# Building the table of tokens per item slot with one-hot matmuls on the chip instead of a scatter through DRAM

A Trainium2 kernel in raw Bass, reviewed for correctness before it was run.

## The reference

~~~python
import math
import jax
import jax.numpy as jnp
from jax import lax
import numpy as np
D_MODEL = 1024
BATCH = 1
SEQ = 256
DEPTH = 2
HEAD_DIM = 64
N_HEADS_GDN = 6
N_HEADS_DSW = 6
N_HEADS_SB = 4
D_GDN = N_HEADS_GDN * HEAD_DIM
D_DSW = N_HEADS_DSW * HEAD_DIM
D_SB = N_HEADS_SB * HEAD_DIM
D_MIX = D_GDN + D_DSW + D_SB
CONV_WIDTH = 4
GDN_CHUNK = 64
DSW_CONFIGS = ((128, 1), (512, 4), (2048, 16))
SB_BLOCK = 128
D_FF = 2816
N_EXPERTS = 8
TOP_K = 2
MOE_D_FF = 3584
PLE_DIM = 256
N_DENSE = (DEPTH + 1) // 2
N_MOE = DEPTH // 2
RMS_EPS = 1e-6
IN_SPLITS = (D_GDN,) * 4 + (N_HEADS_GDN,) * 2 + (D_DSW,) * 3 + (D_SB,) * 3
D_IN = 4 * D_GDN + 2 * N_HEADS_GDN + 3 * D_DSW + 3 * D_SB
kernel_name = 'hybrid_gdn_dilated_stickbreaking_moe'
F32 = jnp.float32
def rms_norm(x, w):
    xf = x.astype(F32)
    y = xf * lax.rsqrt(jnp.mean(xf * xf, axis=-1, keepdims=True) + RMS_EPS)
    return (y * w.astype(F32)).astype(x.dtype)
def l2_normalize(x):
    xf = x.astype(F32)
    return xf * lax.rsqrt(jnp.sum(xf * xf, axis=-1, keepdims=True) + RMS_EPS)
def to_heads(t, n_heads):
    b, s, _ = t.shape
    return t.reshape(b, s, n_heads, -1).transpose(0, 2, 1, 3)
def from_heads(t):
    b, h, s, d = t.shape
    return t.transpose(0, 2, 1, 3).reshape(b, s, h * d)
def causal_depthwise_conv(x, w):
    c = x.shape[-1]
    y = lax.conv_general_dilated(
        x, w.astype(x.dtype)[:, None, :], window_strides=(1,),
        padding=[(CONV_WIDTH - 1, 0)], dimension_numbers=('NWC', 'WIO', 'NWC'),
        feature_group_count=c)
    return jax.nn.silu(y)
def gated_delta_rule(q, k, v, g, beta):
    b, h, s, dk = q.shape
    dv = v.shape[-1]
    c = GDN_CHUNK
    n = s // c
    def chunks(t):
        t = t.astype(F32).reshape(b, h, n, c, *t.shape[3:])
        return jnp.moveaxis(t, 2, 0)
    q = chunks(q) * (dk ** -0.5)
    k, v, g, beta = chunks(k), chunks(v), chunks(g), chunks(beta)
    G = jnp.cumsum(g, axis=-1)
    idx = jnp.arange(c)
    causal = idx[:, None] >= idx[None, :]
    strict = idx[:, None] > idx[None, :]
    decay = jnp.exp(jnp.where(causal, G[..., :, None] - G[..., None, :], -jnp.inf))
    kk = jnp.einsum('nbhid,nbhjd->nbhij', k, k)
    tri = jnp.where(strict, beta[..., :, None] * kk * decay, 0.0) + jnp.eye(c, dtype=F32)
    rhs = jnp.concatenate([v * beta[..., None], k * (beta * jnp.exp(G))[..., None]], axis=-1)
    sol = lax.linalg.triangular_solve(tri, rhs, left_side=True, lower=True, unit_diagonal=True)
    u, w = sol[..., :dv], sol[..., dv:]
    qk = jnp.einsum('nbhid,nbhjd->nbhij', q, k) * decay
    q_dec = q * jnp.exp(G)[..., None]
    k_dec = k * jnp.exp(G[..., -1:] - G)[..., None]
    g_tot = jnp.exp(G[..., -1])[..., None, None]
    def step(state, xs):
        u_n, w_n, qk_n, q_n, k_n, gt_n = xs
        v_new = u_n - jnp.einsum('bhcd,bhde->bhce', w_n, state)
        o_n = jnp.einsum('bhcd,bhde->bhce', q_n, state) + jnp.einsum('bhij,bhje->bhie', qk_n, v_new)
        state = state * gt_n + jnp.einsum('bhcd,bhce->bhde', k_n, v_new)
        return state, o_n
    s0 = jnp.zeros((b, h, dk, dv), F32)
    _, o = lax.scan(step, s0, (u, w, qk, q_dec, k_dec, g_tot))
    return jnp.moveaxis(o, 0, 2).reshape(b, h, s, dv)
def gdn_mixer(q, k, v, z, a, bl, conv_w, a_log, dt_bias, norm_w):
    qkv = causal_depthwise_conv(jnp.concatenate([q, k, v], axis=-1), conv_w)
    q, k, v = jnp.split(qkv, 3, axis=-1)
    q = l2_normalize(to_heads(q, N_HEADS_GDN))
    k = l2_normalize(to_heads(k, N_HEADS_GDN))
    v = to_heads(v, N_HEADS_GDN)
    g = -jnp.exp(a_log.astype(F32)) * jax.nn.softplus(a.astype(F32) + dt_bias.astype(F32))
    beta = jax.nn.sigmoid(bl.astype(F32))
    o = gated_delta_rule(q, k, v, g.transpose(0, 2, 1), beta.transpose(0, 2, 1))
    o = from_heads(rms_norm(o, norm_w))
    return (o * jax.nn.silu(z.astype(F32))).astype(z.dtype)
def alibi_slopes(n):
    return 2.0 ** (-8.0 * (jnp.arange(n, dtype=F32) + 1.0) / n)
def dilated_window_attention(q, k, v, slopes, window, dilation):
    b, h, s, d = q.shape
    r = dilation
    span = window // dilation
    blk = span
    L = s // r
    nb = -(-L // blk)
    lp = nb * blk
    def sub(t):
        t = t.reshape(b, h, L, r, d).transpose(0, 1, 3, 2, 4)
        t = jnp.pad(t, ((0, 0), (0, 0), (0, 0), (0, lp - L), (0, 0)))
        return t.reshape(b, h, r, nb, blk, d)
    def with_prev(t):
        prev = jnp.pad(t[:, :, :, :-1], ((0, 0), (0, 0), (0, 0), (1, 0), (0, 0), (0, 0)))
        return jnp.concatenate([prev, t], axis=4)
    qb = sub(q)
    kc, vc = with_prev(sub(k)), with_prev(sub(v))
    scores = jnp.einsum('bhrnqd,bhrnkd->bhrnqk', qb, kc).astype(F32) * (d ** -0.5)
    qi = jnp.arange(blk)[:, None]
    ki = jnp.arange(2 * blk)[None, :]
    dist = qi - ki + blk
    n_idx = jnp.arange(nb)[:, None, None]
    valid = (dist >= 0) & (dist <= span) & (n_idx * blk + ki - blk >= 0)
    bias = -slopes[:, None, None, None, None] * (dist * r).astype(F32)
    scores = jnp.where(valid, scores + bias, -jnp.inf)
    m = jnp.max(scores, axis=-1, keepdims=True)
    e = jnp.exp(scores - m)
    den = jnp.sum(e, axis=-1, keepdims=True)
    o = jnp.einsum('bhrnqk,bhrnkd->bhrnqd', e, vc.astype(F32)) / den
    lse = (m + jnp.log(den))[..., 0]
    def unsub(t):
        t = t.reshape(b, h, r, lp, *t.shape[5:])[:, :, :, :L]
        t = jnp.moveaxis(t, 2, 3)
        return t.reshape(b, h, s, *t.shape[4:])
    return unsub(o), unsub(lse)
def dsw_mixer(q, k, v):
    slopes = alibi_slopes(N_HEADS_DSW)
    outs = []
    lses = []
    for window, dilation in DSW_CONFIGS:
        o_c, lse_c = dilated_window_attention(q, k, v, slopes, window, dilation)
        outs.append(o_c)
        lses.append(lse_c)
    wts = jax.nn.softmax(jnp.stack(lses, axis=0), axis=0)
    return jnp.sum(wts[..., None] * jnp.stack(outs, axis=0), axis=0)
def stick_breaking_attention(q, k, v):
    b, h, s, d = q.shape
    nb = s // SB_BLOCK
    kf = k.astype(F32)
    vf = v.astype(F32)
    qb = jnp.moveaxis(q.astype(F32).reshape(b, h, nb, SB_BLOCK, d), 2, 0) * (d ** -0.5)
    key_pos = jnp.arange(s)
    def block(args):
        q_blk, start = args
        z = jnp.einsum('bhqd,bhkd->bhqk', q_blk, kf)
        t = start + jnp.arange(SB_BLOCK)
        before = key_pos[None, :] < t[:, None]
        log_keep = jnp.where(before, jax.nn.log_sigmoid(-z), 0.0)
        suffix = lax.cumsum(log_keep, axis=3, reverse=True) - log_keep
        a = jnp.where(before, jnp.exp(jax.nn.log_sigmoid(z) + suffix), 0.0)
        return jnp.einsum('bhqk,bhkd->bhqd', a, vf)
    o = lax.map(block, (qb, jnp.arange(nb) * SB_BLOCK))
    return jnp.moveaxis(o, 0, 2).reshape(b, h, s, d)
def token_mixers(hn, w_in, conv_w, a_log, dt_bias, gdn_norm_w, dsw_norm_w, sb_norm_w, w_out):
    proj = hn @ w_in
    cuts = [int(c) for c in np.cumsum(IN_SPLITS)[:-1]]
    (gq, gk, gv, gz, ga, gb, dq, dk, dv, sq, sk, sv) = jnp.split(proj, cuts, axis=-1)
    o_gdn = gdn_mixer(gq, gk, gv, gz, ga, gb, conv_w, a_log, dt_bias, gdn_norm_w)
    o_dsw = dsw_mixer(to_heads(dq, N_HEADS_DSW), to_heads(dk, N_HEADS_DSW), to_heads(dv, N_HEADS_DSW))
    o_dsw = from_heads(rms_norm(o_dsw, dsw_norm_w))
    o_sb = stick_breaking_attention(to_heads(sq, N_HEADS_SB), to_heads(sk, N_HEADS_SB), to_heads(sv, N_HEADS_SB))
    o_sb = from_heads(rms_norm(o_sb, sb_norm_w))
    o = jnp.concatenate([o_gdn.astype(hn.dtype), o_dsw.astype(hn.dtype), o_sb.astype(hn.dtype)], axis=-1)
    return o @ w_out
def swiglu(x, w1, w3, w2):
    return (jax.nn.silu(x @ w1) * (x @ w3)) @ w2
def moe_swiglu(x, router_w, w1, w3, w2):
    logits = (x @ router_w).astype(F32)
    top_val, top_idx = lax.top_k(logits, TOP_K)
    top_w = jax.nn.softmax(top_val, axis=-1)
    gates = jnp.sum(jax.nn.one_hot(top_idx, N_EXPERTS, dtype=F32) * top_w[..., None], axis=-2)
    y = jnp.zeros(x.shape, F32)
    for e in range(N_EXPERTS):
        y = y + gates[..., e:e + 1] * swiglu(x, w1[e], w3[e], w2[e]).astype(F32)
    return y.astype(x.dtype)
def setup_inputs(seed: int = 0) -> dict:
    key = jax.random.key(seed)
    ks = jax.random.split(key, 24)
    def nrm(k, shape, scale):
        return scale * jax.random.normal(k, shape, F32)
    dt = jnp.exp(jax.random.uniform(ks[6], (DEPTH, N_HEADS_GDN), F32, math.log(1e-3), math.log(1e-1)))
    return {
        'x': nrm(ks[0], (BATCH, SEQ, D_MODEL), 1.0),
        'p': nrm(ks[1], (DEPTH, BATCH, SEQ, PLE_DIM), 1.0),
        'attn_norm_w': 1.0 + nrm(ks[2], (DEPTH, D_MODEL), 0.02),
        'w_in': nrm(ks[3], (DEPTH, D_MODEL, D_IN), D_MODEL ** -0.5),
        'conv_w': nrm(ks[4], (DEPTH, CONV_WIDTH, 3 * D_GDN), CONV_WIDTH ** -0.5),
        'a_log': jnp.log(jax.random.uniform(ks[5], (DEPTH, N_HEADS_GDN), F32, 1.0, 16.0)),
        'dt_bias': dt + jnp.log(-jnp.expm1(-dt)),
        'gdn_norm_w': 1.0 + nrm(ks[7], (DEPTH, HEAD_DIM), 0.02),
        'dsw_norm_w': 1.0 + nrm(ks[8], (DEPTH, HEAD_DIM), 0.02),
        'sb_norm_w': 1.0 + nrm(ks[9], (DEPTH, HEAD_DIM), 0.02),
        'w_out': nrm(ks[10], (DEPTH, D_MIX, D_MODEL), D_MIX ** -0.5),
        'ffn_norm_w': 1.0 + nrm(ks[11], (DEPTH, D_MODEL), 0.02),
        'ffn_w1': nrm(ks[12], (N_DENSE, D_MODEL, D_FF), D_MODEL ** -0.5),
        'ffn_w3': nrm(ks[13], (N_DENSE, D_MODEL, D_FF), D_MODEL ** -0.5),
        'ffn_w2': nrm(ks[14], (N_DENSE, D_FF, D_MODEL), D_FF ** -0.5),
        'router_w': nrm(ks[15], (N_MOE, D_MODEL, N_EXPERTS), D_MODEL ** -0.5),
        'moe_w1': nrm(ks[16], (N_MOE, N_EXPERTS, D_MODEL, MOE_D_FF), D_MODEL ** -0.5),
        'moe_w3': nrm(ks[17], (N_MOE, N_EXPERTS, D_MODEL, MOE_D_FF), D_MODEL ** -0.5),
        'moe_w2': nrm(ks[18], (N_MOE, N_EXPERTS, MOE_D_FF, D_MODEL), MOE_D_FF ** -0.5),
        'ple_proj': nrm(ks[19], (DEPTH, PLE_DIM, D_MODEL), PLE_DIM ** -0.5),
        'ple_norm_w': 1.0 + nrm(ks[20], (DEPTH, D_MODEL), 0.02),
        'ple_gate': nrm(ks[21], (DEPTH, D_MODEL, D_MODEL), D_MODEL ** -0.5),
        'final_norm_w': 1.0 + nrm(ks[22], (D_MODEL,), 0.02),
    }
def reference(x, p, attn_norm_w, w_in, conv_w, a_log, dt_bias, gdn_norm_w, dsw_norm_w,
              sb_norm_w, w_out, ffn_norm_w, ffn_w1, ffn_w3, ffn_w2, router_w, moe_w1,
              moe_w3, moe_w2, ple_proj, ple_norm_w, ple_gate, final_norm_w):
    h = x
    for i in range(DEPTH):
        hn = rms_norm(h, attn_norm_w[i])
        h = h + token_mixers(hn, w_in[i], conv_w[i], a_log[i], dt_bias[i], gdn_norm_w[i],
                             dsw_norm_w[i], sb_norm_w[i], w_out[i])
        hn = rms_norm(h, ffn_norm_w[i])
        j = i // 2
        if i % 2 == 0:
            h = h + swiglu(hn, ffn_w1[j], ffn_w3[j], ffn_w2[j])
        else:
            h = h + moe_swiglu(hn, router_w[j], moe_w1[j], moe_w3[j], moe_w2[j])
        gate = jax.nn.sigmoid(rms_norm(h, ple_norm_w[i]) @ ple_gate[i])
        h = h + (p[i] @ ple_proj[i]) * gate
    return rms_norm(h, final_norm_w)
_drawn_inputs = setup_inputs
def setup_inputs(seed=0):
    import zlib
    import numpy as np
    out = dict(_drawn_inputs(seed))
    spreads = {}
    factors = {'gdn_norm_w': 18.714,
     'dsw_norm_w': 8.245,
     'sb_norm_w': 9.881,
     'ple_norm_w': 200.0,
     'final_norm_w': 22.621,
     'ffn_norm_w': 4.719}
    for name, (base, spread) in spreads.items():
        noise = np.random.default_rng([zlib.crc32(name.encode()), seed]).standard_normal(out[name].shape)
        drawn = base * np.exp(spread * noise) if base else spread * noise
        out[name] = jnp.asarray(drawn.astype(out[name].dtype))
    for name, factor in factors.items():
        out[name] = (out[name] * factor).astype(out[name].dtype)
    return out
~~~

## The kernel before

This version passed the check below.

Parts that the change does not touch are left out, as marked.

~~~python
from contextlib import ExitStack
import numpy as np
import concourse.bass as bass
from concourse import mybir
ALU = mybir.AluOpType
ACT = mybir.ActivationFunctionType
F32 = mybir.dt.float32
F32R = mybir.dt.float32r
I32 = mybir.dt.int32
AX_X = mybir.AxisListType.X
P = 128
T, D = 256, 1024
NB = T // P
KC = D // P
DEPTH = 2
HD = 64
HG, HW, HS = 6, 6, 4
DG, DW, DS = HG * HD, HW * HD, HS * HD
CONV = 4
FF = 2816
NF = FF // P
NE, TOPK, MFF = 8, 2, 3584
NJ = MFF // 512
PLE = 256
EPS = 1e-6
SCALE = HD ** -0.5
SLOPES = [2.0 ** (-8.0 * (i + 1.0) / HW) for i in range(HW)]
WINDOWS = ((128, 1), (512, 4), (2048, 16))
FAR = -1e30
HALF = P // 2
NS = 5
NBIG = NE - NS
PAIRED = NBIG - 1
# ... lines 34 to 36 left out
MORE = most_extra_items()
NI = NE + MORE
WHOLE0 = NS + MORE
PAIRS, RUN, TURN, LAST = 1, 2, 3, 4
ROUND_PHASE = {"to_whole": PAIRS, "to_small": PAIRS, "small": RUN, "turn": TURN, "last": LAST}
BEFORE = {"to_whole": "to_small", "to_small": "to_whole", "small": "small", "turn": "small", "last": "turn"}
AFTER = {"to_whole": "to_small", "to_small": "to_whole", "small": "small", "turn": "last"}
WRAPS = {"to_whole": 1, "to_small": 0, "small": 1, "turn": 0, "last": 0}
FIRST = 4
RING, LEAD = 6, 4
ITEM_RING, ITEM_LEAD = 7, 5
OVER = 3
SPARE = 9280
SLOT = 2048
GS, GW = 4, 384
HEAD_PARTS = ((DG, HW, 0), (0, HG, NB * HW), (DG + DW, HS, NB * (HW + HG)))
OUT_CHUNKS = (3, 4, 5, 0, 1, 2, 6, 7)
OUT_TILES = ((0, 2, 1), (2, 1, 1), (3, 2, 3), (5, 1, 3), (6, 2, 2))
NLEV = 7
SMALL = 4
SIDE = 1 << SMALL
NBLK = P // SIDE
NSYS = NB * HG
NPAIR = NSYS * NBLK
CQ = 9
CA = 10
# ... lines 63 to 127 left out
EARLY, LATE = (0, 1), (2, 3)
ASIDE = (("exp", (-1, -1, -1, 0, 0, 0)), ("E", (0, 0, 1, 2, 2, 3)), ("F", (1, 1, 2, 3, 3, 3)), ("log1p", (3,)),
         ("squares", (3,)), ("gate", (6,)), ("softplus", (7, 7, 7, 7)), ("scales", (8,)), ("CS", (11, 11, 11, 11)),
         ("splits", (7, 10)))
WHO_ASIDE = {"E": "v", "F": "v", "CS": "v"}
# ... lines 133 to 199 left out
def ple_tiles(t):
    L = 0
# ... lines 202 to 264 left out
def plan_tiles():
# ... lines 266 to 276 left out
    mixer_tiles(t, 1)
    t.add(("PP", 1, 1, 0), 5, "a")
    t.add(("LG",), 6, "a")
    t.add(("LT",), 7, "v")
    t.add(("PP", 1, 0, 1), 6, "a")
    t.add(("POS",), 1, "v")
    t.add(("PP", 1, 1, 1), 7, "a")
    gather_tiles(t, "first")
    t.add(("A", "first", 0), 0, "a")
    t.add(("B", "first", 0), 1, "a")
    t.begin(PAIRS)
    small_round_tiles(t, "to_whole")
    whole_round_tiles(t, "to_small")
    t.close_loop(PAIRED)
    t.begin(RUN)
    small_round_tiles(t, "small")
    t.close_loop(0)
    t.begin(TURN)
    small_round_tiles(t, "turn")
# ... lines 296 to 384 left out
CONSTS = {}
# ... lines 386 to 391 left out
NCONST = _at
def shape_constants():
# ... lines 394 to 403 left out
    put("slots", np.tile(i, (P, 1)))
    put("places", np.tile(i % HALF, (P, 1)))
# ... lines 406 to 418 left out
    put("lower8", np.tile((np.arange(NE)[None, :] < np.arange(NE)[:, None]).reshape(1, -1), (P, 1)))
    put("expert", np.tile(np.arange(NE), (P, 1)))
    put("item", np.tile(np.arange(NI), (P, 1)))
# ... lines 422 to 424 left out
COL_NORM = lambda occ: occ * KC
COL_CONV = 3 * DEPTH * KC
COL_ROUTER = COL_CONV + DEPTH * CQ * CONV
NCOL = COL_ROUTER + KC * NE
ROW_ALOG, ROW_DT = 0, DEPTH * HG
ROW_HN = lambda L, i: 2 * DEPTH * HG + (L * 3 + i) * HD
NROW = 2 * DEPTH * HG + DEPTH * 3 * HD
def build(nc, x, stream, experts, columns, rows, final_w, consts, out):
# ... lines 433 to 459 left out
    with ExitStack() as ctx:
        def sb(name, shape, dt=F32):
            return ctx.enter_context(nc.sbuf_tensor(name, shape, dt))
        def sem(name):
            return ctx.enter_context(nc.semaphore(name))
        ps = ctx.enter_context(nc.psum_tensor("ps", [P, 8, 512], F32))
        with nc.sbuf_tensor("raw", [P, RING, SLOT], F32) as raw:
            pass
        wlo = sb("wlo", [P, RING, SLOT], F32R)
        with nc.sbuf_tensor("upper", [P, RING, SLOT], F32) as upper:
# ... lines 470 to 473 left out
        rws = sb("rws", [P, NROW])
        h = sb("h", [P, NB, D])
        hn = sb("hn", [P, NB, D])
        with nc.sbuf_tensor("attn", [P, 2 * KC * T], F32) as attn:
            pass
        xh = sb("xh", [P, KC * T], F32R)
        xl = sb("xl", [P, KC * T], F32R)
        with nc.sbuf_tensor("scores", [P, 4 * T + 384], F32) as scores:
            pass
        gh = sb("gh", [P, 2, T], F32R)
        gl = sb("gl", [P, 2, T], F32R)
        sb("more_scores", [P, 384])
        rh, rl = gh[:, 0, 0:KC * NE], gl[:, 0, 0:KC * NE]
        table = sb("table", [1, NI + 4], I32)
        token = sb("token", [P, NB], I32)
        to_slot = sb("to_slot", [P, NB * TOPK], I32)
        to_y = sb("to_y", [P, NB * TOPK], I32)
        slot_token = sb("slot_token", [P, NI], I32)
        now_token = sb("now_token", [P, 1], I32)
        x_rows = nc.dram_tensor("x_rows", (T, D), F32, kind="Internal").ap()
        y_rows = nc.dram_tensor("y_rows", (1 + NI * P, D), F32, kind="Internal").ap()
        m_rows, xt_rows, x_inv_rows = (nc.dram_tensor(n, (NSYS * (P + 1), P), F32, kind="Internal").ap()
                                       for n in ("m_rows", "xt_rows", "x_inv_rows"))
        slots_dram = nc.dram_tensor("slots_dram", (P * NI, 1), I32, kind="Internal").ap()
        sizes = dict(xc=CQ * (T + 3) + 1, qkv=CQ * T, att=CA * T, z=NB * DG, dva=NB * HW * (HD + 1), sva=NB * DS,
                     dec=1536, mt=1536, xt=1536, xi=1536, ab=24, em=30, lnp=12, beta=12, g=12, gc=18, xa=12,
                     e1=24, gx=12, eg=12, ss=64, rs=72, rstd=2, nm=12, rden=12,
                     n2=24, enq=12, nk=12)
        off, place = 0, {}
        for k, w in sizes.items():
            place[k] = (off, w)
            off += w
        with nc.sbuf_tensor("work", [P, off], F32) as work:
            pass
        sb("work_ahead", [P, SPARE])
        more_lo, more_hi = (sb(name, [P, SLOT], F32R) for name in ("more_lo", "more_hi"))
        sb("work_behind", [P, off - SPARE - 2 * SLOT])
        def area(name, start=0, width=None):
            a, w = place[name]
            return work[:, a + start:a + start + (w - start if width is None else width)]
        def cc(name, start=0, width=None):
            a, w = CONSTS[name]
            return cst[:, a + start:a + start + (w - start if width is None else width)]
# ... lines 517 to 555 left out
        osq = (attn[:, KC * T + 768:KC * T + 1536], area("dec", 0, NB * DG), attn[:, KC * T + 1536:KC * T + 2048])
        def part(start, width):
            return work[:, start:start + width]
        ffs = [part(256 * i, 256) for i in range(2)]
        ffp = [part(512 + 256 * i, 256) for i in range(2)]
        sig = [part(512 * i, 512) for i in range(2)]
        sgp = [part(1024 + 512 * i, 512) for i in range(2)]
        ms = [part(512 * i, 512) for i in range(2)]
        mg = [part(1024 + 512 * i, 512) for i in range(2)]
        mTh, mTl = ([x[:, 1024 + 512 * i:1536 + 512 * i] for i in range(2)] for x in (xh, xl))
        pick = part(4096, 256).rearrange("p (b s) -> p b s", b=NB)
        pickg = part(4352, 256).rearrange("p (b s) -> p b s", b=NB)
        back = part(4608, 256)
        logits = part(4608, 256)[0:NE]
        ysb = part(4864, 1024)
        def ple_part(b, m):
            return part(2048 + D * b + 512 * m, 512)
        taken = [5888]
        def some(width):
            taken[0] += width
            return part(taken[0] - width, width)
        def by_block(width=NE):
            return some(NB * width).rearrange("p (b e) -> p b e", b=NB)
        lg, rank, sel, gate, exl, pos1, pos_extra, item_of, past, of_first = (by_block() for _ in range(10))
        top, den, pos_first = (some(NB) for _ in range(3))
        pos_last, gate_last = (some(NB) for _ in range(2))
        over, over_two, extras, oidx, extra_item, second_item, busy_rank, main_item, room, room_two, moved, is_first = (
            some(NE) for _ in range(12))
        past_two, of_last = by_block(), by_block()
        cum, tabf, first_product = some(24), some(NI + 4), some(NE)
        count_order = some(NE)
        pairs = [some(128).rearrange("p (b e f) -> p b e f", b=NB, e=NE) for i in range(2)]
        of_main, of_extra, of_second, item_expert = (some(NI * NE).rearrange("p (r e) -> p r e", e=NE) for i in range(4))
        ranked = some(TOPK * 16).rearrange("p (k b e) -> p k b e", k=TOPK, b=NB)
        chosen = some(6 * 16).rearrange("p (a k b e) -> p a k b e", a=3, k=TOPK, b=NB)
        of_rank = some(12).rearrange("p (a k b) -> p a k b", a=3, k=TOPK)
        slot_row, y_row, y_kept, row_gate = (some(NB * TOPK) for _ in range(4))
        assert taken[0] <= place["z"][0]
        gated_part = [part(place["sva"][0] + 256 * i, 256) for i in range(2)]
        turned_pair = [xh[:, 1024 + 512 * i:1536 + 512 * i].rearrange("p (c s) -> p c s", s=P) for i in range(2)]
        x_pair = xh[:, 0:KC * P].rearrange("p (k s) -> p k s", s=P)
        yg = [hn[:, 1, :]] + [part(SPARE + 2 * SLOT + D * i, D) for i in range(2)] + [part(place["z"][0], D)]
        xg = hn[:, 0, :]
        nil = part(place["mt"][0], D)
        finw = cc("levels", 0, D)
        res = part(4096, NB * D).rearrange("p (b c) -> p b c", b=NB)
        s_in, s_small, s_cst = sem("x_landed"), sem("small_inputs_landed"), sem("constants_landed")
        s_fw = sem("final_weight_landed")
# ... lines 604 to 630 left out
        s_sel, s_tab, s_pick = sem("experts_selected"), sem("item_table_ready"), sem("item_selection_ready")
        s_begin = sem("first_expert_ready")
        s_mh, s_ml = sem("small_product_upper_ready"), sem("small_product_pair_ready")
        s_nil, s_zero = sem("zeros_ready"), sem("tables_zeroed")
        s_clear = [sem(f"inverse_rows_zeroed_{n}") for n in range(2)]
        s_mout, s_coupled = sem("couplings_written"), sem("couplings_landed")
        s_sinv = sem("small_inverses_ready")
        s_sout = [sem(f"small_inverses_written_{n}") for n in range(2)]
        s_xin = [sem(f"small_inverses_landed_{n}") for n in range(2)]
        s_xrow, s_rows, s_slot = sem("normalised_rows_written"), sem("row_numbers_ready"), sem("slots_written")
        s_stok = sem("slot_tokens_landed")
        s_xg, s_yw = sem("item_rows_landed"), sem("item_results_written")
        s_yg = [sem(f"earlier_results_landed_{n}") for n in range(NB * TOPK)]
        s_resv, s_resa = sem("upper_columns_of_result_ready"), sem("lower_columns_of_result_ready")
        s_lasts, s_pre = sem("last_rstd_ready"), sem("weighted_rows_ready")
        s_total, s_root = sem("last_squares_added"), sem("last_roots_ready")
        def channel(c):
            return xc[:, c, 3:3 + T] if c < CQ else att[:, c - CQ, :]
        def bank(key, start=0, width=512):
            return ps[:, tiles.at[key]["bank"], start:start + width]
# ... lines 651 to 705 left out
        def weights(key, start, width):
            n = load_at[key]
            return upper_slot(n)[:, start:start + width], lower_slot(n)[:, start:start + width]
        def joined(ap, lev, odd):
            w = 1 << lev
            return ap.rearrange("p (c two w) -> p c two w", two=2, w=w)[:, :, odd, :]
        def packed(ap, lev):
            return ap.rearrange("p (c w) -> p c w", w=1 << lev)
        def rows_of_systems(ap):
            return ap.rearrange("(s p) i -> p s i", p=P + 1)[0:P]
        def diagonal_blocks(ap):
            r = (P + 1) * P // NBLK
            flat = ap.rearrange("a i -> (a i)").rearrange("(q r) -> q r", r=r)
            return flat[:, 0:SIDE * P].rearrange("q (j c) -> q j c", c=P)[:, :, 0:SIDE]
        items_before = {ph: 16 * (n - n_before) // per_load for ph, n in first_load.items()}
        def square(ap):
            return ap[0:NPAIR].rearrange("p (j i) -> p j i", i=SIDE)
        block = ctx.enter_context(nc.Block())
# ... lines 724 to 799 left out
        def _(pool):
            st = Count(s_pstep)
            def rstd(occ):
# ... lines 803 to 808 left out
                pool.wait_ge(st.sem, st.n)
                nc.gpsimd.tensor_tensor(area("rstd", 0, 2), area("rs", 70, 2), area("rs", 32, 2), ALU.pow).then_inc(s_rstd, 1)
            def head_rstd(L):
                _, count, start = HEAD_PARTS[0]
# ... lines 813 to 819 left out
            def small_inverses(L):
                drained(pool, ("N2", L), "v")
                nc.gpsimd.memset(small[0:NPAIR], 0.0).then_inc(st.sem, st.up())
                pool.wait_ge(st.sem, st.n)
                nc.gpsimd.memset(small[0:NPAIR, 0:SIDE * SIDE:SIDE + 1], 1.0).then_inc(st.sem, st.up())
                pool.wait_ge(st.sem, st.n)
                pool.wait_ge(s_coupled, 16 * L + 16)
# ... lines 827 to 839 left out
                pool.wait_ge(s_sinv, 2 * L + 1)
                nc.gpsimd.tensor_copy(square(small_t), small[0:NPAIR].rearrange("p (j i) -> p i j", i=SIDE)).then_inc(s_sinv, 1)
            def mixers(L):
                rstd(3 * L)
# ... lines 844 to 851 left out
                if L == 0:
                    pool.wait_ge(s_cst, 16)
                    nc.gpsimd.memset(part(place["xt"][0], NSYS * (P + 1)), 0.0).then_inc(st.sem, st.up())
                    pool.wait_ge(st.sem, st.n)
                    for rows_out, signal in ((xt_rows, s_clear[0]), (x_inv_rows, s_clear[1])):
                        pool.dma_start(rows_out.rearrange("a i -> (a i)").rearrange("(p c) -> p c", p=P),
                                       part(place["xt"][0], NSYS * (P + 1))).then_inc(signal, 16)
                for g in range(GS):
                    pool.wait_ge(s_dexp, GS * L + g + 1)
# ... lines 861 to 879 left out
                for lev in range(SMALL, NLEV):
                    for g in range(GS):
                        if lev < NLEV - 1:
                            filled(pool, ("P", L, lev, g))
                            mask(lev + 1, g)
                        for kind, k in aside(lev, g):
                            if kind == "scales":
                                head_rstd(L)
            def zeros():
                nc.gpsimd.memset(slot_token[:, :], 0).then_inc(s_nil, 1)
                nc.gpsimd.memset(nil, 0.0).then_inc(s_nil, 1)
                pool.wait_ge(s_nil, 2)
                pool.dma_start(slots_dram.rearrange("(p i) c -> p (i c)", p=P), slot_token[:, :]).then_inc(s_zero, 16)
                pool.dma_start(y_rows[0:1, :], nil[0:1, :]).then_inc(s_yw, 16)
                pool.dma_start(y_rows[1 + P * NS:, :].rearrange("(i p) c -> p i c", p=P),
                               nil.unsqueeze(1).broadcast_to([P, NI - NS, D])).then_inc(s_zero, 16)
                pool.dma_start(y_rows[1:1 + P * NS, :].rearrange("(i p) c -> p i c", p=P)[HALF:P],
                               nil[HALF:P].unsqueeze(1).broadcast_to([HALF, NS, D])).then_inc(s_zero, 16)
                pool.wait_ge(s_zero, 48)
                pool.wait_ge(s_yw, 16)
            def slots():
                pool.wait_ge(s_rows, 2)
                for b in range(NB):
                    for k in range(TOPK):
                        n = NB * k + b
                        pool.indirect_dma_start(slots_dram, bass.IndirectOffsetOnAxis(ap=to_slot[:, n:n + 1], axis=0),
                                                token[:, b:b + 1], None).then_inc(s_slot, 16)
                pool.wait_ge(s_slot, 16 * NB * TOPK)
                pool.dma_start(slot_token[:, :], slots_dram.rearrange("(p i) c -> p (i c)", p=P)).then_inc(s_stok, 16)
                pool.wait_ge(s_stok, 16)
            def pause():
                nc.gpsimd.tensor_tensor(area("rs", 62, 1), area("rs", 32, 1), area("rs", 33, 1), ALU.add)
            def item_rows(ph, item, now):
                before = BEFORE[ph]
                filled(pool, ("GA", before, 0 if small_next(before) else 1), now, WRAPS[ph])
                pause()
                nc.gpsimd.tensor_copy(now_token[:, :], slot_token[:, bass.ds(item, 1)])
                pool.drain()
                count = HALF if small_next(ph) else P
                pool.indirect_dma_start(xg[0:count], None, x_rows,
                                        bass.IndirectOffsetOnAxis(ap=now_token[0:count, 0:1], axis=0)).then_inc(s_xg, 16)
            def item_results(ph, item, now):
                count = HALF if small_now(ph) else P
                drained(pool, ("YY", ph, 1), "v" if small_now(ph) else "a", now)
                pool.dma_start(y_rows[bass.ds(item * P + 1, count), :], ysb[0:count]).then_inc(s_yw, 16)
                pool.wait_ge(s_yw, through(items_before[ph] + 32, now, "rows"))
            def earlier_results():
                for n in range(NB * TOPK):
                    pool.indirect_dma_start(yg[n], None, y_rows,
                                            bass.IndirectOffsetOnAxis(ap=to_y[:, n:n + 1], axis=0)).then_inc(s_yg[n], 16)
            nc.gpsimd.memset(area("rs", 32, 32), -0.5).then_inc(st.sem, st.up())
            pool.wait_ge(st.sem, st.n)
            mixers(0)
            rstd(1)
            zeros()
            rstd(2)
            mixers(1)
            rstd(4)
            pool.wait_ge(s_hn, NB)
            pool.dma_start(x_rows.rearrange("(b p) c -> p b c", p=P), hn[:, :, :]).then_inc(s_xrow, 16)
            slots()
            pool.wait_ge(s_xrow, 16)
            filled(pool, ("GA", "first", 0))
            with pool.Fori(0, PAIRED) as i:
                item_rows("to_whole", i + WHOLE0, Now(PAIRS, i))
                item_results("to_whole", i, Now(PAIRS, i))
                item_rows("to_small", i + 1, Now(PAIRS, i))
                item_results("to_small", i + WHOLE0, Now(PAIRS, i))
            filled(pool, ("GA", "to_small", 0), Now(RUN, 0))
            pool.wait_ge(s_tab, 1)
            rounds = pool.value_load(table[0:1, NI:NI + 1], min_val=NS - 1 - PAIRED, max_val=NS - 1 - PAIRED + MORE)
            with pool.Fori(0, rounds) as r:
                item_rows("small", r + (PAIRED + 1), Now(RUN, r))
                item_results("small", r + PAIRED, Now(RUN, r))
            item_rows("turn", NI - 1, Now(TURN, rounds))
            item_results("turn", rounds + PAIRED, Now(TURN, rounds))
            pause()
# ... lines 957 to 959 left out
            for b in range(NB):
                pool.wait_ge(s_ple, 4 + 2 * b + 1)
                nc.gpsimd.tensor_tensor(res[:, b, 0:512], h[:, b, 0:512], finw[:, 0:512], ALU.mult).then_inc(s_pre, 1)
        def residual_ready(eng, occ, b, m, items):
            if occ == 0:
# ... lines 965 to 974 left out
        def _(act):
# ... lines 976 to 1012 left out
            def mixers(L):
# ... lines 1014 to 1093 left out
                def head_roots(n):
# ... lines 1095 to 1099 left out
                    else:
                        act.wait_ge(s_oss, 3 * L + 2)
                        nc.scalar.activation(roots, area("ss", start, NB * count), ACT.Sqrt, scale=1.0 / HD,
                                             bias=cc("eps")).then_inc(s_osr, 1)
                for k in range(HS):
                    filled(act, ("Z", L, k))
# ... lines 1106 to 1354 left out
            def root(b):
                act.wait_ge(s_total, b + 1)
                nc.scalar.activation(area("rs", 70 + b, 1), area("rs", 68 + b, 1), ACT.Sqrt, scale=1.0 / D,
                                     bias=cc("eps")).then_inc(s_root, 1)
            def result(b):
                act.wait_ge(s_pre, b + 1)
# ... lines 1361 to 1370 left out
        def _(dve):
# ... lines 1372 to 1389 left out
            def lower_part(key, hi, lo, it=None):
                drained(dve, key, "a", it)
                nc.vector.tensor_tensor(lo, bank(key), hi.bitcast(F32), ALU.subtract).then_inc(s_free["v"], 1)
            def heads(ap, n=HG):
                return ap.rearrange("p (h e) -> p h e", h=n)
            def per_head(ap, n=HG):
                return ap.unsqueeze(2).broadcast_to([P, n, HD])
            def gates(L):
# ... lines 1398 to 1511 left out
            def delta(L):
                def beside(kind, k):
# ... lines 1514 to 1535 left out
                    elif kind == "softplus":
# ... lines 1537 to 1539 left out
                        step()
                        nc.vector.tensor_tensor(es(L, k), es(L, k), cc("earlier"), ALU.mult).then_inc(s_sps, 1)
                    elif kind == "CS":
                        filled(dve, ("CS", L, k))
# ... lines 1544 to 1814 left out
            step()
            nc.vector.tensor_scalar(sel, rank, TOPK - 0.5, None, ALU.is_lt).then_inc(s_sel, 1)
            filled(dve, ("POS",))
            nc.vector.scalar_tensor_tensor(out=count_order, in0=cc("expert"), scalar=1.0 / (2 * NE), in1=bank(("POS",), 16, NE),
# ... lines 1819 to 1831 left out
            step()
            nc.vector.tensor_scalar(is_first, busy_rank, 0.5, None, ALU.is_lt).then_inc(st.sem, st.up())
            nc.vector.tensor_scalar(room, busy_rank, NS - 0.5, float(HALF), ALU.is_gt, ALU.mult).then_inc(st.sem, st.up())
            step()
            nc.vector.tensor_tensor(first_product, is_first, cc("expert"), ALU.mult).then_inc(st.sem, st.up())
            nc.vector.tensor_tensor(of_first, pos1, by_expert(is_first), ALU.mult).then_inc(st.sem, st.up())
            nc.vector.scalar_tensor_tensor(out=main_item, in0=room, scalar=MORE / HALF, in1=busy_rank, op0=ALU.mult,
                                           op1=ALU.add).then_inc(st.sem, st.up())
            nc.vector.tensor_scalar(room_two, room, 2.0 * HALF, None, ALU.add).then_inc(st.sem, st.up())
            nc.vector.tensor_scalar(room, room, float(HALF), None, ALU.add).then_inc(st.sem, st.up())
            step()
            nc.vector.tensor_reduce(tabf[:, NI + 1:NI + 2], first_product, AX_X, ALU.add).then_inc(st.sem, st.up())
            nc.vector.tensor_reduce(pos_first, of_first, AX_X, ALU.add).then_inc(st.sem, st.up())
            step()
            nc.vector.tensor_copy(table[0:1, NI + 1:NI + 2], tabf[0:1, NI + 1:NI + 2]).then_inc(s_begin, 1)
            first_selection()
            dve.wait_ge(s_lex, 1)
# ... lines 1849 to 1862 left out
            nc.vector.tensor_tensor(pairs[0][:, 0], extras.unsqueeze(1).broadcast_to(one), lower8,
                                    ALU.mult).then_inc(st.sem, st.up())
            nc.vector.tensor_reduce(tabf[:, NI:NI + 1], extras, AX_X, ALU.add).then_inc(st.sem, st.up())
            step()
            nc.vector.tensor_reduce(oidx, pairs[0][:, 0], AX_X, ALU.add).then_inc(st.sem, st.up())
            nc.vector.tensor_scalar(tabf[:, NI:NI + 1], tabf[:, NI:NI + 1], NS - 1.0 - PAIRED, None, ALU.add).then_inc(
                st.sem, st.up())
            per_item = [P, NI, NE]
            item_number = cc("item").unsqueeze(2).broadcast_to(per_item)
            nc.vector.tensor_tensor(of_main, main_item.unsqueeze(1).broadcast_to(per_item), item_number,
                                    ALU.is_equal).then_inc(st.sem, st.up())
            step()
            nc.vector.tensor_scalar(extra_item, oidx, float(NS), None, ALU.add).then_inc(st.sem, st.up())
            nc.vector.tensor_scalar(second_item, oidx, NS + 1.0, None, ALU.add).then_inc(st.sem, st.up())
            step()
            nc.vector.tensor_tensor(of_extra, extra_item.unsqueeze(1).broadcast_to(per_item), item_number,
                                    ALU.is_equal).then_inc(st.sem, st.up())
            nc.vector.tensor_tensor(of_second, second_item.unsqueeze(1).broadcast_to(per_item), item_number,
                                    ALU.is_equal).then_inc(st.sem, st.up())
            nc.vector.tensor_tensor(moved, extra_item, main_item, ALU.subtract).then_inc(st.sem, st.up())
            nc.vector.tensor_scalar(ranked[:, 0], rank, 0.5, None, ALU.is_lt).then_inc(st.sem, st.up())
            nc.vector.tensor_scalar(past, pos_extra, 0.5, None, ALU.is_gt).then_inc(st.sem, st.up())
            nc.vector.tensor_scalar(past_two, pos_extra, HALF + 0.5, None, ALU.is_gt).then_inc(st.sem, st.up())
# ... lines 1886 to 1903 left out
            nc.vector.tensor_tensor(item_expert, of_extra, cc("expert").unsqueeze(1).broadcast_to(per_item),
                                    ALU.mult).then_inc(st.sem, st.up())
            for k in range(TOPK):
                nc.vector.tensor_tensor(chosen[:, 0, k], ranked[:, k], item_of, ALU.mult).then_inc(st.sem, st.up())
                nc.vector.tensor_tensor(chosen[:, 1, k], ranked[:, k], past, ALU.mult).then_inc(st.sem, st.up())
                nc.vector.tensor_tensor(chosen[:, 2, k], ranked[:, k], gate, ALU.mult).then_inc(st.sem, st.up())
            step()
            nc.vector.tensor_reduce(tabf[:, 0:NI], item_expert, AX_X, ALU.add).then_inc(st.sem, st.up())
            for a in range(3):
                nc.vector.tensor_reduce(of_rank[:, a], chosen[:, a], AX_X, ALU.add).then_inc(st.sem, st.up())
            step()
            nc.vector.tensor_copy(table[0:1, 0:NI + 1], tabf[0:1, 0:NI + 1]).then_inc(s_tab, 1)
            gathered_pair("first")
            item, place_in, g = (of_rank[:, a].rearrange("p k b -> p (k b)") for a in range(3))
            nc.vector.tensor_copy(token[:, :], cc("token")).then_inc(st.sem, st.up())
            nc.vector.tensor_copy(row_gate, g).then_inc(st.sem, st.up())
            nc.vector.scalar_tensor_tensor(out=slot_row, in0=place_in, scalar=float(NI), in1=item, op0=ALU.mult,
                                           op1=ALU.add).then_inc(st.sem, st.up())
            nc.vector.scalar_tensor_tensor(out=y_row, in0=item, scalar=float(P), in1=place_in, op0=ALU.mult,
                                           op1=ALU.add).then_inc(st.sem, st.up())
            nc.vector.tensor_scalar(y_kept, item, NI - 1.5, None, ALU.is_lt).then_inc(st.sem, st.up())
            step()
            nc.vector.tensor_scalar(slot_row, slot_row, -float(NI), None, ALU.add).then_inc(st.sem, st.up())
            nc.vector.tensor_tensor(y_row, y_row, y_kept, ALU.mult).then_inc(st.sem, st.up())
            step()
            nc.vector.tensor_copy(to_slot[:, :], slot_row).then_inc(s_rows, 1)
            nc.vector.tensor_copy(to_y[:, :], y_row).then_inc(s_rows, 1)
            split.behind(("WO", 1, 1, 1))
            split.behind(("LG",))
            split.behind(("A", "first", 0))
            def last_places():
                of_it = by_expert(of_main[:, NI - 1, :])
                nc.vector.tensor_tensor(of_last, pos1, of_it, ALU.mult).then_inc(st.sem, st.up())
                nc.vector.tensor_tensor(of_first, gate, of_it, ALU.mult).then_inc(st.sem, st.up())
                step()
                nc.vector.tensor_reduce(pos_last, of_last, AX_X, ALU.add).then_inc(st.sem, st.up())
                nc.vector.tensor_reduce(gate_last, of_first, AX_X, ALU.add).then_inc(st.sem, st.up())
                step()
                nc.vector.tensor_scalar(pos_last, pos_last, -1.0, None, ALU.add).then_inc(st.sem, st.up())
                step()
            def earlier_result(n):
                dve.wait_ge(s_yg[n], 16)
                v = h[:, n % NB, :]
                nc.vector.scalar_tensor_tensor(out=v, in0=yg[n], scalar=row_gate[:, n:n + 1], in1=v, op0=ALU.mult,
                                               op1=ALU.add).then_inc(st.sem, st.up())
            def turned(ph, j, it):
# ... lines 1950 to 1979 left out
                small_results(ph, now)
            def rest_of_item(ph, it):
                for j in range(1, NJ):
                    turned(ph, j - 1, it)
                    split.behind(("A", ph, j), it)
                    product(ph, j, it)
                    if j < NJ - 1:
                        split.behind(("B", ph, j), it)
                    if ph == "last" and j == 1:
                        last_places()
                        last_selection()
                    if ph == "last" and 2 <= j < 2 + NB * TOPK:
                        if j == 4:
                            step()
                        earlier_result(j - 2)
                if ph != "last":
                    gathered_pair(ph, it)
                split.behind(("B", ph, NJ - 1), it, most=2 if ph != "last" else 1)
                turned(ph, NJ - 1, it)
# ... lines 1999 to 2055 left out
        def _(pe):
# ... lines 2057 to 2212 left out
            def delta(L):
# ... lines 2214 to 2302 left out
                def heads_of(key, wait, lhs, rhs, out=None, which=range(HG)):
# ... lines 2304 to 2308 left out
                    ins.then_inc(s_fill, 1)
                def system(ap, b):
                    return lambda k: ap[:, system_at(k, b)]
                def state(k):
# ... lines 2313 to 2440 left out
            for start in (NE, 2 * NE):
                pe.matmul(bank(("POS",), start, NE), ones, sel[:, 0, :], start=True, stop=False)
                ins = pe.matmul(bank(("POS",), start, NE), cc("upto") if start == NE else ones, sel[:, 1, :], start=False,
                                stop=True)
            ins.then_inc(s_fill, 1)
            def first_gather():
                pe.wait_ge(s_pick, 1)
                pe.wait_ge(s_hn, NB)
                key = ("GA", "first", 0)
                opened(key)
                for k in range(KC):
                    for b in range(NB):
                        ins = pe.matmul(bank(key, HALF * k, HALF), hn[:, b, P * k:P * k + P], pick[:, b, 0:HALF],
                                        start=(b == 0), stop=(b == NB - 1))
                ins.then_inc(s_fill, 1)
            def gather_ready(ph, now):
                pe.wait_ge(s_xg, through(items_before[ph] + 16, now, "rows"))
                for half in range(1 if small_next(ph) else 2):
                    opened(("GA", ph, half), now)
            def gather(ph, now):
                if small_next(ph):
                    key = ("GA", ph, 0)
                    for k in range(KC):
                        ins = pe.transpose(bank(key, HALF * k, HALF), xg[0:HALF, P * k:P * k + P], ident[0:HALF, 0:HALF])
                    ins.then_inc(s_fill, 1)
                    return
                for half in range(2):
                    key = ("GA", ph, half)
                    for q in range(4):
                        k = 4 * half + q
# ... lines 2471 to 2647 left out
            def rest_of_item(ph, it):
# ... lines 2649 to 2671 left out
                last_turn()
                drained(pe, ("GA", ph, 0), "v", it)
                up_pair("A", ph, 0, it)
                up_pair("B", ph, 0, it)
                down(ph, NJ - 1, it)
            ple_products(1, 1)
            first_gather()
            drained(pe, ("GA", "first", 0), "v")
            up_pair("A", "first", 0)
            up_pair("B", "first", 0)
            pe.wait_ge(s_free["v"], tiles.start[PAIRS]["v"])
            pe.wait_ge(s_free["a"], tiles.start[PAIRS]["a"])
            with pe.Fori(0, PAIRED) as i:
                rest_of_small("to_whole", Now(PAIRS, i))
                rest_of_item("to_small", Now(PAIRS, i))
            pe.wait_ge(s_free["v"], tiles.start[RUN]["v"])
            pe.wait_ge(s_free["a"], tiles.start[RUN]["a"] - 2)
            pe.wait_ge(s_tab, 1)
            rounds = pe.value_load(table[0:1, NI:NI + 1], min_val=NS - 1 - PAIRED, max_val=NS - 1 - PAIRED + MORE)
            with pe.Fori(0, rounds) as r:
                rest_of_small("small", Now(RUN, r))
# ... lines 2693 to 2704 left out
def kernel(**inputs):
# ... lines 2706 to 2761 left out
    for name, v in given.items():
        v = np.ascontiguousarray(v)
        arrays[f"in_{name}"] = v
        args[name] = nc.dram_tensor(f"in_{name}", v.shape, mybir.dt.from_np(v.dtype), kind="ExternalInput").ap()
    out = nc.dram_tensor("out", (T, D), F32, kind="ExternalOutput").ap()
# ... lines 2767 to 2770 left out
~~~

## The change

The MoE part needs a table that names, for each item and place, the token whose normalised row must be gathered. The earlier version scattered token numbers into a DRAM table with four indirect DMAs and read it back. This version builds a one-hot matrix over places and a token-weighted one-hot matrix over items on VectorE, and accumulates their product in a new PSUM tile `("SL",)` between the first item's `A` and `B` products. VectorE copies the result to `slot_token`, and the result row numbers, needed only near the end, are computed later, inside the last item.

~~~diff
--- before.py
+++ after.py
@@ -282,8 +282,9 @@
     t.add(("POS",), 1, "v")
     t.add(("PP", 1, 1, 1), 7, "a")
     gather_tiles(t, "first")
     t.add(("A", "first", 0), 0, "a")
+    t.add(("SL",), 3, "v")
     t.add(("B", "first", 0), 1, "a")
     t.begin(PAIRS)
     small_round_tiles(t, "to_whole")
     whole_round_tiles(t, "to_small")
@@ -484,18 +485,15 @@
         gl = sb("gl", [P, 2, T], F32R)
         sb("more_scores", [P, 384])
         rh, rl = gh[:, 0, 0:KC * NE], gl[:, 0, 0:KC * NE]
         table = sb("table", [1, NI + 4], I32)
-        token = sb("token", [P, NB], I32)
-        to_slot = sb("to_slot", [P, NB * TOPK], I32)
         to_y = sb("to_y", [P, NB * TOPK], I32)
         slot_token = sb("slot_token", [P, NI], I32)
         now_token = sb("now_token", [P, 1], I32)
         x_rows = nc.dram_tensor("x_rows", (T, D), F32, kind="Internal").ap()
         y_rows = nc.dram_tensor("y_rows", (1 + NI * P, D), F32, kind="Internal").ap()
         m_rows, xt_rows, x_inv_rows = (nc.dram_tensor(n, (NSYS * (P + 1), P), F32, kind="Internal").ap()
                                        for n in ("m_rows", "xt_rows", "x_inv_rows"))
-        slots_dram = nc.dram_tensor("slots_dram", (P * NI, 1), I32, kind="Internal").ap()
         sizes = dict(xc=CQ * (T + 3) + 1, qkv=CQ * T, att=CA * T, z=NB * DG, dva=NB * HW * (HD + 1), sva=NB * DS,
                      dec=1536, mt=1536, xt=1536, xi=1536, ab=24, em=30, lnp=12, beta=12, g=12, gc=18, xa=12,
                      e1=24, gx=12, eg=12, ss=64, rs=72, rstd=2, nm=12, rden=12,
                      n2=24, enq=12, nk=12)
@@ -565,8 +563,9 @@
         mTh, mTl = ([x[:, 1024 + 512 * i:1536 + 512 * i] for i in range(2)] for x in (xh, xl))
         pick = part(4096, 256).rearrange("p (b s) -> p b s", b=NB)
         pickg = part(4352, 256).rearrange("p (b s) -> p b s", b=NB)
         back = part(4608, 256)
+        at_place = part(4352, NB * TOPK * P).rearrange("p (n s) -> p n s", s=P)
         logits = part(4608, 256)[0:NE]
         ysb = part(4864, 1024)
         def ple_part(b, m):
             return part(2048 + D * b + 512 * m, 512)
@@ -588,9 +587,10 @@
         of_main, of_extra, of_second, item_expert = (some(NI * NE).rearrange("p (r e) -> p r e", e=NE) for i in range(4))
         ranked = some(TOPK * 16).rearrange("p (k b e) -> p k b e", k=TOPK, b=NB)
         chosen = some(6 * 16).rearrange("p (a k b e) -> p a k b e", a=3, k=TOPK, b=NB)
         of_rank = some(12).rearrange("p (a k b) -> p a k b", a=3, k=TOPK)
-        slot_row, y_row, y_kept, row_gate = (some(NB * TOPK) for _ in range(4))
+        y_row, y_kept, row_gate = (some(NB * TOPK) for _ in range(3))
+        item_token = some(NB * TOPK * NI).rearrange("p (n i) -> p n i", i=NI)
         assert taken[0] <= place["z"][0]
         gated_part = [part(place["sva"][0] + 256 * i, 256) for i in range(2)]
         turned_pair = [xh[:, 1024 + 512 * i:1536 + 512 * i].rearrange("p (c s) -> p c s", s=P) for i in range(2)]
         x_pair = xh[:, 0:KC * P].rearrange("p (k s) -> p k s", s=P)
@@ -636,10 +636,10 @@
         s_mout, s_coupled = sem("couplings_written"), sem("couplings_landed")
         s_sinv = sem("small_inverses_ready")
         s_sout = [sem(f"small_inverses_written_{n}") for n in range(2)]
         s_xin = [sem(f"small_inverses_landed_{n}") for n in range(2)]
-        s_xrow, s_rows, s_slot = sem("normalised_rows_written"), sem("row_numbers_ready"), sem("slots_written")
-        s_stok = sem("slot_tokens_landed")
+        s_xrow, s_rows = sem("normalised_rows_written"), sem("result_row_numbers_ready")
+        s_places = sem("places_of_tokens_ready")
         s_xg, s_yw = sem("item_rows_landed"), sem("item_results_written")
         s_yg = [sem(f"earlier_results_landed_{n}") for n in range(NB * TOPK)]
         s_resv, s_resa = sem("upper_columns_of_result_ready"), sem("lower_columns_of_result_ready")
         s_lasts, s_pre = sem("last_rstd_ready"), sem("weighted_rows_ready")
@@ -885,29 +885,17 @@
                         for kind, k in aside(lev, g):
                             if kind == "scales":
                                 head_rstd(L)
             def zeros():
-                nc.gpsimd.memset(slot_token[:, :], 0).then_inc(s_nil, 1)
                 nc.gpsimd.memset(nil, 0.0).then_inc(s_nil, 1)
-                pool.wait_ge(s_nil, 2)
-                pool.dma_start(slots_dram.rearrange("(p i) c -> p (i c)", p=P), slot_token[:, :]).then_inc(s_zero, 16)
+                pool.wait_ge(s_nil, 1)
                 pool.dma_start(y_rows[0:1, :], nil[0:1, :]).then_inc(s_yw, 16)
                 pool.dma_start(y_rows[1 + P * NS:, :].rearrange("(i p) c -> p i c", p=P),
                                nil.unsqueeze(1).broadcast_to([P, NI - NS, D])).then_inc(s_zero, 16)
                 pool.dma_start(y_rows[1:1 + P * NS, :].rearrange("(i p) c -> p i c", p=P)[HALF:P],
                                nil[HALF:P].unsqueeze(1).broadcast_to([HALF, NS, D])).then_inc(s_zero, 16)
-                pool.wait_ge(s_zero, 48)
+                pool.wait_ge(s_zero, 32)
                 pool.wait_ge(s_yw, 16)
-            def slots():
-                pool.wait_ge(s_rows, 2)
-                for b in range(NB):
-                    for k in range(TOPK):
-                        n = NB * k + b
-                        pool.indirect_dma_start(slots_dram, bass.IndirectOffsetOnAxis(ap=to_slot[:, n:n + 1], axis=0),
-                                                token[:, b:b + 1], None).then_inc(s_slot, 16)
-                pool.wait_ge(s_slot, 16 * NB * TOPK)
-                pool.dma_start(slot_token[:, :], slots_dram.rearrange("(p i) c -> p (i c)", p=P)).then_inc(s_stok, 16)
-                pool.wait_ge(s_stok, 16)
             def pause():
                 nc.gpsimd.tensor_tensor(area("rs", 62, 1), area("rs", 32, 1), area("rs", 33, 1), ALU.add)
             def item_rows(ph, item, now):
                 before = BEFORE[ph]
@@ -923,8 +911,9 @@
                 drained(pool, ("YY", ph, 1), "v" if small_now(ph) else "a", now)
                 pool.dma_start(y_rows[bass.ds(item * P + 1, count), :], ysb[0:count]).then_inc(s_yw, 16)
                 pool.wait_ge(s_yw, through(items_before[ph] + 32, now, "rows"))
             def earlier_results():
+                pool.wait_ge(s_rows, 1)
                 for n in range(NB * TOPK):
                     pool.indirect_dma_start(yg[n], None, y_rows,
                                             bass.IndirectOffsetOnAxis(ap=to_y[:, n:n + 1], axis=0)).then_inc(s_yg[n], 16)
             nc.gpsimd.memset(area("rs", 32, 32), -0.5).then_inc(st.sem, st.up())
@@ -936,11 +925,10 @@
             mixers(1)
             rstd(4)
             pool.wait_ge(s_hn, NB)
             pool.dma_start(x_rows.rearrange("(b p) c -> p b c", p=P), hn[:, :, :]).then_inc(s_xrow, 16)
-            slots()
             pool.wait_ge(s_xrow, 16)
-            filled(pool, ("GA", "first", 0))
+            drained(pool, ("SL",), "v")
             with pool.Fori(0, PAIRED) as i:
                 item_rows("to_whole", i + WHOLE0, Now(PAIRS, i))
                 item_results("to_whole", i, Now(PAIRS, i))
                 item_rows("to_small", i + 1, Now(PAIRS, i))
@@ -1914,24 +1902,29 @@
             step()
             nc.vector.tensor_copy(table[0:1, 0:NI + 1], tabf[0:1, 0:NI + 1]).then_inc(s_tab, 1)
             gathered_pair("first")
             item, place_in, g = (of_rank[:, a].rearrange("p k b -> p (k b)") for a in range(3))
-            nc.vector.tensor_copy(token[:, :], cc("token")).then_inc(st.sem, st.up())
-            nc.vector.tensor_copy(row_gate, g).then_inc(st.sem, st.up())
-            nc.vector.scalar_tensor_tensor(out=slot_row, in0=place_in, scalar=float(NI), in1=item, op0=ALU.mult,
-                                           op1=ALU.add).then_inc(st.sem, st.up())
-            nc.vector.scalar_tensor_tensor(out=y_row, in0=item, scalar=float(P), in1=place_in, op0=ALU.mult,
-                                           op1=ALU.add).then_inc(st.sem, st.up())
-            nc.vector.tensor_scalar(y_kept, item, NI - 1.5, None, ALU.is_lt).then_inc(st.sem, st.up())
-            step()
-            nc.vector.tensor_scalar(slot_row, slot_row, -float(NI), None, ALU.add).then_inc(st.sem, st.up())
-            nc.vector.tensor_tensor(y_row, y_row, y_kept, ALU.mult).then_inc(st.sem, st.up())
-            step()
-            nc.vector.tensor_copy(to_slot[:, :], slot_row).then_inc(s_rows, 1)
-            nc.vector.tensor_copy(to_y[:, :], y_row).then_inc(s_rows, 1)
+            for k in range(TOPK):
+                for b in range(NB):
+                    n = NB * k + b
+                    nc.vector.tensor_scalar(at_place[:, n, :], cc("slots"), 1.0, place_in[:, n:n + 1], ALU.add, ALU.is_equal)
+                    ins = nc.vector.tensor_scalar(item_token[:, n, :], cc("item"), item[:, n:n + 1], cc("token", b, 1),
+                                                  ALU.is_equal, ALU.mult)
+            ins.then_inc(s_places, 1)
             split.behind(("WO", 1, 1, 1))
+            filled(dve, ("SL",))
+            nc.vector.tensor_copy(slot_token[:, :], bank(("SL",), 0, NI)).then_inc(s_free["v"], 1)
             split.behind(("LG",))
             split.behind(("A", "first", 0))
+            def result_rows():
+                nc.vector.tensor_copy(row_gate, g).then_inc(st.sem, st.up())
+                nc.vector.scalar_tensor_tensor(out=y_row, in0=item, scalar=float(P), in1=place_in, op0=ALU.mult,
+                                               op1=ALU.add).then_inc(st.sem, st.up())
+                nc.vector.tensor_scalar(y_kept, item, NI - 1.5, None, ALU.is_lt).then_inc(st.sem, st.up())
+                step()
+                nc.vector.tensor_tensor(y_row, y_row, y_kept, ALU.mult).then_inc(st.sem, st.up())
+                step()
+                nc.vector.tensor_copy(to_y[:, :], y_row).then_inc(s_rows, 1)
             def last_places():
                 of_it = by_expert(of_main[:, NI - 1, :])
                 nc.vector.tensor_tensor(of_last, pos1, of_it, ALU.mult).then_inc(st.sem, st.up())
                 nc.vector.tensor_tensor(of_first, gate, of_it, ALU.mult).then_inc(st.sem, st.up())
@@ -1985,8 +1978,9 @@
                     product(ph, j, it)
                     if j < NJ - 1:
                         split.behind(("B", ph, j), it)
                     if ph == "last" and j == 1:
+                        result_rows()
                         last_places()
                         last_selection()
                     if ph == "last" and 2 <= j < 2 + NB * TOPK:
                         if j == 4:
@@ -2452,8 +2446,15 @@
                     for b in range(NB):
                         ins = pe.matmul(bank(key, HALF * k, HALF), hn[:, b, P * k:P * k + P], pick[:, b, 0:HALF],
                                         start=(b == 0), stop=(b == NB - 1))
                 ins.then_inc(s_fill, 1)
+            def slot_tokens():
+                pe.wait_ge(s_places, 1)
+                opened(("SL",))
+                for n in range(NB * TOPK):
+                    ins = pe.matmul(bank(("SL",), 0, NI), at_place[:, n, :], item_token[:, n, :], start=(n == 0),
+                                    stop=(n == NB * TOPK - 1))
+                ins.then_inc(s_fill, 1)
             def gather_ready(ph, now):
                 pe.wait_ge(s_xg, through(items_before[ph] + 16, now, "rows"))
                 for half in range(1 if small_next(ph) else 2):
                     opened(("GA", ph, half), now)
@@ -2677,8 +2678,9 @@
             ple_products(1, 1)
             first_gather()
             drained(pe, ("GA", "first", 0), "v")
             up_pair("A", "first", 0)
+            slot_tokens()
             up_pair("B", "first", 0)
             pe.wait_ge(s_free["v"], tiles.start[PAIRS]["v"])
             pe.wait_ge(s_free["a"], tiles.start[PAIRS]["a"])
             with pe.Fori(0, PAIRED) as i:
~~~

## The check

The check is the build for the chip, then a run in the instruction-level simulator with its race detector on. The run must end, and the outputs must be finite and agree with the reference within bounds. The ways it can end:

A. it passes
B. a data race: two accesses to the same memory (SBUF, PSUM or DRAM) that nothing orders, a PSUM bank conflict among them
C. a semaphore race: a wait that different increments can meet, or an increment or clear that is not ordered with a wait and can change what the wait sees
D. deadlock or hang: instructions wait on each other for ever, whether the build finds the cycle, the simulator stops, or the run times out
E. NaN or inf turns up in an output or on the way
F. wrong values: finite, but they differ from the reference by more than the check allows
G. a read of memory that was never written or still holds another tile's data, or an access out of bounds
H. the build refuses the kernel: no space, an operand or instruction that the hardware rules do not allow, or a check of the builder such as low-precision accumulation
I. the chip stops the program with an error

## The review, before the run

**Order of VectorE against TensorE (least trusted).** TensorE runs `up_pair("A", "first", 0)`, `slot_tokens()`, `up_pair("B", "first", 0)`. VectorE computes the one-hots, runs `split.behind(("WO", 1, 1, 1))`, blocks in `filled(dve, ("SL",))`, and only then runs `split.behind(("LG",))`. If `A` needed a weight split that sits behind `LG`, the two engines would wait on each other for ever.

The split code is not shown, so this rests on counting with `LEAD = 4`.
- Let X be the last `WO` load.
- `ple_proj` has 2 × 1024 columns and the transposed `p` has 2 × 256. Together they exceed one `SLOT` of 2048, so they probably take loads X+1 and X+2.
- `A` has 8 × 512 = 4096 columns, which gives loads X+3 and X+4.
- Splitting up to X + `LEAD` behind `WO` covers `A`. X+5, the first load of `B`, is one that TensorE reaches after `SL`.

With a single PLE load there is more margin. The cycle does not close under either count.

**Fill and free counts.** The plan adds `A`, `SL`, `B`, and TensorE increments `s_fill` in that order. The VectorE drains run `GA first`, then `SL`, as planned. TensorE waits for `tiles.start[PAIRS]["v"]` before the loop, so `SL` is drained before bank 3 is used inside it. `opened(("SL",))` covers the bank's earlier tile.

**`at_place`, columns 4352 to 4864.** It overlays `pickg`, `back` and `logits`.
- `logits` is last read by the `LT` transposes, and VectorE has already consumed `LT`.
- `pick` ends at 4352 and `ysb` starts at 4864, so neither is touched.
- The visible call that needs `pickg` is `last_selection()`. It comes after VectorE waited for `SL`, so TensorE has finished reading.

**Producer signal.** Only the last of eight VectorE instructions carries `then_inc(s_places, 1)`. VectorE is a strict FIFO, so its completion covers the earlier seven. The `of_rank` scalars were settled by a `step()` before the table copy.

**Space.** With `MORE` worked out as 4, `NI` is 12. The `some` areas end at 5888 + 1194 = 7082, below `place["z"][0]` = 2332 + 2304 + 2560 = 7196.

**Values.** The old row was `(place - 1) * NI + item`. The new test `slots + 1 == place_in` keeps the one-based place. Each (place, item) has at most one token, so each sum is one integer up to 255, exact in fp32 and in the int32 copy. Unused slots become 0, as the old memset gave. All 128 × 12 entries are written, so dropping that memset leaves no unwritten read.

**PSUM group.** Four consecutive matmuls go into one bank, with `start` only on the first and `stop` on the last. Nothing else accumulates there meanwhile.

**Instruction form.** One `tensor_scalar` mixes an immediate with a pointer scalar; the other uses two fp32 pointers. The Trainium skill's page on DVE scalar operands requires a shared dtype only for two pointers and allows an fp32 immediate beside one. All operands start at partition 0.

**GpSimd.** `drained(pool, ("SL",), "v")` replaces `filled(pool, ("GA", "first", 0))`. TensorE fills `SL` after `GA`, so `hn` is still free before `xg` is overwritten, and `s_xrow` still protects the row write. `zeros()` now issues two DMAs on `s_zero` and waits for 32, and one memset on `s_nil` and waits for 1.

**Late row numbers.** `result_rows()` runs once, at `ph == "last" and j == 1`. It reads `of_rank`, which nothing shown overwrites, and steps before each dependent use. `earlier_results()` waits for `s_rows` at 1, and the first `earlier_result` comes at j = 2. VectorE needs nothing from those gathers before signalling. `row_gate` is settled by the same steps.

**Chances.** A 79%, B 6%, C 1%, D 7%, E 0.5%, F 2.5%, G 1%, H 2.5%, I 0.5%.

Forecast: A

## The result

The version passed the check. It also gave the right result on a Trainium2 chip.

## Why

The check ended in a pass, and the same version gave the right result on the chip. No run with a part left out is shown, so each slip below is reasoned from the code and marked "not run".

**The two engines' orders.** In code order, VectorE signals `s_places`, runs `split.behind(("WO", 1, 1, 1))`, waits in `filled(dve, ("SL",))`, then runs `split.behind(("LG",))`. TensorE runs `up_pair("A", "first", 0)`, then `slot_tokens()`, then `up_pair("B", "first", 0)`. A cycle would close if `A`, or anything else TensorE does before `SL`, wanted a split or other work that stands behind VectorE's `SL` wait. The run ended, so there was none. How many loads of margin remain is not settled, because the split code is left out.

**Plan and counts.** `t.add(("SL",), 3, "v")` stands between `A` and `B`, in TensorE's order, and VectorE frees the tile once. TensorE then waits for `tiles.start[PAIRS]["v"]` before the loop. With the tile planned on the wrong side of `B`, the fill order would no longer match the plan (not run).

**One-hot inputs.** `place_in` and `item` are per-partition scalars made by `tensor_reduce`. A `step()` stands between those reductions and the copy to `table`, ahead of the new `tensor_scalar` lines. The Trainium skill's VectorE page reports that such a scalar, read by the next op with no semaphore, is stale on trn2. The eight new ops do not read each other. The last one carries `s_places`, and the queue is in order, so TensorE sees all eight.

**Overlay.** `at_place` covers columns 4352 to 4864, the areas of `pickg` and `back`. It stops where `ysb` starts and begins where `pick` ends. VectorE has seen `SL` filled before it goes on to `last_selection()`, so TensorE has read the one-hots by then.

**Values.** For each slot and item the product sums at most one nonzero token number, and there are only 256 tokens. `slots + 1 == place_in` turns the one-based place into a row, as the old `-float(NI)` did. With `cc("places")` in its place, which repeats after 64, rows 64 to 127 would have received the tokens of places 1 to 64 (not run). An empty slot gets 0, which the old memset used to supply, and the copy writes all of `slot_token`.

**GpSimd's gate.** `drained(pool, ("SL",), "v")` orders the copy into `slot_token` before the first `item_rows`. It also covers the dropped `filled` on `("GA", "first", 0)`, because TensorE fills `SL` after `GA`. So `hn[:, 0, :]`, which is `xg`, is not overwritten while `first_gather` reads it. The `x_rows` write is covered by the kept wait on `s_xrow`.

**Row numbers moved late.** The old `slots()` waited for `s_rows` and so covered `to_y` as well. With it gone, `pool.wait_ge(s_rows, 1)` in `earlier_results()` is the new order. Without that line the gathers could read `to_y` before it is written (not run).

VectorE calls `result_rows()` at `j == 1` of the last item, before `earlier_result(0)` at `j == 2`. If it were called after `earlier_result(0)`, VectorE would wait for `s_yg[0]` while GpSimd, which raises it, waited for `s_rows` (not run).

**Zeroing.** Two DMAs remain on `s_zero` against a wait of 32, and one memset on `s_nil` against a wait of 1.

## On a chip

The Trainium skill's VectorE page measured a stale read of a reduced scalar on trn2, and the code closes that here with `step()`. The version did give the right result on a Trainium2 chip, though nothing shown says how many runs or inputs that covers.

## The review in hindsight

The forecast was right. The steps that decided it were the two-engine order around `SL`, the value check of the one-based place, and the finding that `drained(pool, ("SL",), "v")` still implies the dropped `GA` wait.

Two places are weaker than they read. The deadlock argument says the PLE tensors "probably take loads X+1 and X+2" and then that "The cycle does not close under either count". That rests on a guess about how loads are cut. The result confirms that no cycle exists, not the count. The review did say openly that the split code was not shown.

The overlay paragraph names `pickg`, `back`, `logits`, `pick` and `ysb`, but not the mixer's own areas in the same columns. By `sizes`, `qkv` spans 2332 to 4636 and `att` begins at 4636, so `at_place` lies across both. Their last readers in layer 1 had to be done as well. The race detector reported nothing there, but the review gave no line for it.

## What to carry to other kernels

When a scatter through DRAM becomes a matmul on the chip, list what the removed code also ordered or initialised: here a wait that covered a second table, a fill wait, and a zeroing memset. Find the line that now does each job. When a new wait is put into two engines' streams, write both streams in code order and look for anything one engine needs that the other produces only after its wait. For scratch laid over old areas, check every earlier tenant of those columns, not only the ones named nearby.
